# A change to a kernel

A Trainium2 kernel in Tile for eight cores. Each change is traced through the code before it is run; then its result is given, and at the end why.

## The inputs

From the reference program:

~~~python
D_MODEL = 1024
BATCH = 1
SEQ = 1024
DEPTH = 1
N_BRANCHES = 4
MIX_W = D_MODEL // 4
N_GROUPS = 4
GROUP_W = MIX_W // N_GROUPS
POOL_WINDOWS = (2, 4, 8, 16)
SHORT_CONV_K = 3
CONFORMER_CONV_K = 31
CHUNK = 128
COL_POOL = 0
COL_SCONV = MIX_W
COL_CONF = 4 * MIX_W
COL_GMLP = 6 * MIX_W
COL_GATE = 8 * MIX_W
IN_COLS = COL_GATE + N_BRANCHES * D_MODEL
MEM_LEN = 256
N_XA_HEADS = 4
XA_HEAD_DIM = D_MODEL // N_XA_HEADS
N_EXPERTS = 16
N_EXPERT_GROUPS = 4
EXPERTS_PER_GROUP = N_EXPERTS // N_EXPERT_GROUPS
GROUP_SCORE_TOPK = 2
TOP_K = 2
D_EXPERT = D_MODEL // 4
ALPHA = (2 * DEPTH) ** 0.25
BETA = (8 * DEPTH) ** -0.25
LN_EPS = 1e-5
kernel_name = 'hybrid_gated_pool_conv_gmlp_xattn_grouped_moe'
~~~

The reference program's inputs, by name, type and shape, before any split over the cores:

~~~text
x: bfloat16 [1, 1024, 1024]
mem: bfloat16 [1, 256, 1024]
w_in: bfloat16 [1, 1024, 6144]
b_gate: bfloat16 [1, 4096]
pool_w: bfloat16 [1, 4, 64, 64]
pool_scale: bfloat16 [1, 256]
sc_conv_w: bfloat16 [1, 3, 256]
cf_conv_w: bfloat16 [1, 31, 256]
cf_ln_g: bfloat16 [1, 256]
cf_ln_b: bfloat16 [1, 256]
gm_ln_g: bfloat16 [1, 256]
gm_ln_b: bfloat16 [1, 256]
gm_ws: bfloat16 [1, 4, 128, 128]
gm_bs: bfloat16 [1, 4, 128]
w_branch: bfloat16 [1, 4, 256, 1024]
w_out: bfloat16 [1, 1024, 1024]
ln1_g: bfloat16 [1, 1024]
ln1_b: bfloat16 [1, 1024]
xa_wq: bfloat16 [1, 1024, 1024]
xa_wkv: bfloat16 [1, 1024, 2048]
xa_wo: bfloat16 [1, 1024, 1024]
ln2_g: bfloat16 [1, 1024]
ln2_b: bfloat16 [1, 1024]
router_w: bfloat16 [1024, 16]
router_b: bfloat16 [16]
moe_w_gu: bfloat16 [1, 16, 1024, 512]
moe_w_down: bfloat16 [1, 16, 256, 1024]
ln3_g: bfloat16 [1, 1024]
ln3_b: bfloat16 [1, 1024]
~~~

## The kernel

This version passes the check below. Parts that the changes do not touch are left out, as marked.

~~~python
import numpy as np
from contextlib import ExitStack
import concourse.bass as bass
from concourse import mybir
from concourse.libnrt import PhysicalAddress, get_dma_mask_from_physical, logical_to_physical_core_id
from concourse.kernels.custom_comms.operand import DstId, remote_transfer
from concourse.replica_groups import get_hbm_peer
F32 = mybir.dt.float32
BF16 = mybir.dt.bfloat16
ACT = mybir.ActivationFunctionType
ALU = mybir.AluOpType
AX = mybir.AxisListType
POOL = mybir.EngineType.Pool
NCORES = 8
TOK = 128
D = 1024
HALO = 32
TH = TOK + HALO
TP = TH + TOK
NE = 16
CAP = 48
EPS = 1e-5
ALPHA = 2.0 ** 0.25
A2 = 2.0 * ALPHA
GROUPS = [list(range(8))]
def input_shard_spec():
    return {}
def _tables():
    import ml_dtypes
    per = np.ones((8, 128, 35), np.float32)
    for h in range(2):
        for p in range(128):
            win = (2, 4, 8, 16)[h * 2 + p // 64]
            per[:, p, h * 17 + 16] = 1.0 / win
            for t in range(16):
                per[0, p, h * 17 + t] = win / min(t + 1, win)
    per[0, :, 34] = 0.0
# ... lines 38 to 48 stand in the diff
def kernel(tc, ins, outs):
    nc = tc.nc
    out = outs[0]
    V = nc.vector
    per_np, cst_np = _tables()
    per_d = nc.inline_tensor(per_np, name="per_tab")
    cst_d = nc.inline_tensor(cst_np, name="cst_tab")
    x = ins["x"][0]
    w_in = ins["w_in"][0].rearrange("(k p) n -> p k n", p=128)
    def wview(ap):
        return ap.rearrange("(k p) n -> p k n", p=128)
    def after(dma, dep):
        tc.add_manual_dep(dma.ins, dep.ins.name,
                          mybir.DependencyInfo(mybir.DependencyClass.Sync, mybir.DependencyReason.DATA),
                          reason="load order")
    def pair_send(cc, sem, dst, src):
        for arm in tc.SwitchCoreId([POOL], n=128):
            peer = get_hbm_peer(arm.pa)
            cc.remote_dma_fused([remote_transfer(dst_ids=[DstId(rid=peer.peer_routing_id, pnc=peer.peer_pid)],
                                                 dma_engine_mask=peer.peer_dma_mask, remote_sem=sem.sem, src=src, dst=dst)])
        cc.wait_inc(sem, 16, acquire=[dst])
    pid = nc.sync.partition_id()
    half = nc.sync.snap(pid % 2)
    prow = nc.sync.snap((pid + 7) % 8)
    peer = nc.sync.snap((pid + 1 + (pid % 2) * 6) % 8)
    with (
        tc.sbuf_pool(name="const", bufs=1) as cp,
        tc.sbuf_pool(name="wts", bufs=1) as wp,
        tc.sbuf_pool(name="act", bufs=1) as ap,
        tc.sbuf_pool(name="small", bufs=3) as sp,
        tc.psum_pool(name="ps", bufs=4) as ps,
        tc.psum_pool(name="psb", bufs=2) as psb,
        ExitStack() as ctx,
    ):
        def pst(shape, dt=F32):
            return ps.tile(shape, dt, tag="ps", name="ps")
        def pbig():
            return psb.tile([128, 1024], F32, tag="pb", name="pb")
        early = ExitStack()
        ep = early.enter_context(tc.sbuf_pool(name="early", bufs=1))
        es = early.enter_context(tc.sbuf_pool(name="esm", bufs=2))
        xo = ap.tile([128, D], BF16, name="xo")
# ... lines 91 to 103 stand in the diff
        memt = ep.tile([128, 2, D], BF16, name="memt")
# ... lines 105 to 111 stand in the diff
        l1b = cp.tile([128, 2, D], BF16, name="l1b")
        wbr = ep.tile([128, 4, 2, 512], BF16, name="wbr")
# ... lines 114 to 126 stand in the diff
            return t
        vpos = {"cf": 0, "sc": 62, "bg": 68, "cf_ln_g": 0, "cf_ln_b": 2, "pool_scale": 4, "gm_bs": 6,
                "ln1_g": 10, "ln1_b": 18, "ln2_g": 26, "ln2_b": 34}
        def vcol(nm, i):
            return vc2[:, vpos[nm] + i:vpos[nm] + i + 1]
        def scw(i):
            return vc1[:, 62 + i:63 + i]
        def rstd_of(mv, eps):
            ve = sp.tile([128, 1], F32, tag="ve", name="ve")
            V.tensor_scalar(ve[:], mv[:, 1:2], eps, None, ALU.add)
            rs = sp.tile([128, 1], F32, tag="rs", name="rs")
# ... lines 138 to 144 stand in the diff
        nc.scalar.dma_start(out=vr1[0:62, :], in_=ins["cf_conv_w"][0].rearrange("k (h c) -> (k h) c", c=128))
        nc.scalar.dma_start(out=vr1[62:68, :], in_=ins["sc_conv_w"][0].rearrange("k (h c) -> (k h) c", c=128))
        nc.sync.dma_start(out=xh[:], in_=x[bass.ds(prow * TOK + (TOK - HALO), HALO), :])
        nc.sync.dma_start(out=xo[:], in_=x[bass.ds(pid * TOK, TOK), :])
        nc.sync.dma_start(out=per[:], in_=per_d[bass.ds(pid, 1), :, :].rearrange("a p t -> (a p) t"))
        w_cf = load_in(1024, 2)
        nc.sync.dma_start(out=bgr[:],
                          in_=ins["b_gate"][0].rearrange("(b h r c) -> h b r c", b=4, h=2, c=128)[bass.ds(half, 1)]
# ... lines 153 to 156 left out
        nc.sync.dma_start(out=xp[:], in_=x[bass.ds(peer * TOK, TOK), :])
        wgt = [load_gate(0)]
        nc.sync.dma_start(out=memt[:], in_=ins["mem"][0].rearrange("(a p) d -> p a d", p=128))
        for nm, n in (("cf_ln_g", 2), ("cf_ln_b", 2), ("pool_scale", 2)):
            nc.gpsimd.dma_start(out=vr2[vpos[nm]:vpos[nm] + n, :], in_=v128(ins[nm][0]))
        nc.gpsimd.dma_start(out=vr2[6:10, :], in_=ins["gm_bs"][0])
# ... lines 163 to 166 left out
        ones1 = cp.tile([1, 128], BF16, name="ones1")
# ... lines 168 to 170 left out
        bd = cp.tile([128, 2, 128], BF16, name="bd")
# ... lines 172 to 197 left out
        cc = cca.enter_context(tc.collective(replica_groups=GROUPS, shared_outs=[kv[:], brP[:], mgR[:]], sems=3))
        s_kv, s_br, s_mg = cc.sems
        last_mm = [None]
        def proj2(wt, c, n=TH):
            p_ = pst([128, 2, n])
# ... lines 203 to 208 left out
        pa = proj2(w_cf, 0)
# ... lines 210 to 221 left out
        mv2 = sp.tile([128, 2], F32, tag="mv", name="mv")
# ... lines 223 to 236 left out
        nc.gpsimd.affine_select(wsm[:], ws_in[:], pattern=[[0, 4], [-1, 128]], compare_op=ALU.is_ge, fill=0.0,
                                base=0, channel_multiplier=1)
# ... lines 239 to 259 left out
        after(nc.sync.dma_start(out=wk[:], in_=kvw[:, :, bass.ds(pid * 128, 128)]), got_s2)
        after(nc.sync.dma_start(out=wv[:], in_=kvw[:, :, bass.ds(pid * 128 + 1024, 128)]), got_s2)
        wgt.append(load_gate(1, got_s2))
        for nm in ("ln1_g", "ln1_b", "ln2_g", "ln2_b"):
# ... lines 264 to 267 left out
        brT = ep.tile([128, 4, 2, 128], BF16, name="brT")
        st = sp.tile([128, 6], F32, tag="st", name="st")
        mv = sp.tile([128, 2], F32, tag="mv", name="mv")
        V.bn_stats(st[:], pcv[:])
        V.bn_aggr(mv[:], st[:])
        rs = rstd_of(mv, 4.0 * EPS)
# ... lines 274 to 283 left out
        for g in range(4):
            s_ = slice(g * 64, (g + 1) * 64)
# ... lines 286 to 316 left out
        s4 = ep.tile([128, 2, TH], F32, name="s4")
        s8 = ep.tile([128, TH], F32, name="s8")
        S = ep.tile([128, 2, 128], F32, name="S")
        pl = ep.tile([128, 2, 128], BF16, name="pl")
        V.tensor_tensor(s2[:, :, 1:TH], zp[:, :, 1:TH], zp[:, :, 0:TH - 1], ALU.add)
        nc.scalar.copy(S[0:64, 0, :], s2[0:64, 0, 32:160])
        V.tensor_tensor(s4[:, :, 3:TH], s2[:, :, 3:TH], s2[:, :, 1:TH - 2], ALU.add)
        nc.scalar.copy(S[64:128, 0, :], s4[64:128, 0, 32:160])
        V.tensor_tensor(s8[:, 7:TH], s4[:, 1, 7:TH], s4[:, 1, 3:TH - 4], ALU.add)
        nc.scalar.copy(S[0:64, 1, :], s8[0:64, 32:160])
        V.tensor_tensor(S[64:128, 1, :], s8[64:128, 32:160], s8[64:128, 24:152], ALU.add)
        perv = per[:, 0:34].rearrange("p (h t) -> p h t", h=2)
        V.tensor_tensor(S[:, :, 0:16], S[:, :, 0:16], perv[:, :, 0:16], ALU.mult)
        pa_ = pst([128, 2, 128])
        for h in range(2):
            V.scalar_tensor_tensor(pl[:, h], S[:, h], per[:, h * 17 + 16:h * 17 + 17], zp[:, h, 32:160], ALU.mult, ALU.subtract)
        pp_ = pst([128, 8, 128], BF16)
# ... lines 334 to 343 stand in the diff
            gt = ep.tile([128, 4, 256], F32, name="gt%d" % b)
            for jj in range(0, 4, 2):
                pg = pst([128, 2, 256])
                for j in range(2):
                    c = (jj + j) * 128
                    for k in range(8):
                        mm = nc.tensor.matmul(pg[:, j, :], lhsT=wg[:, k, c:c + 128], rhs=xT[:, k, HALO:TP],
                                              start=k == 0, stop=k == 7)
                for j in range(2):
                    i = b * 4 + jj + j
# ... lines 354 to 363 stand in the diff
                pm = pst([128, 4, 128], BF16)
                for j in range(4):
                    nc.tensor.transpose(pm[:, j, :], memt[:, a, bass.ts(k + j, 128)], ident)
                V.tensor_copy(memT[:, k:k + 4, a * 128:(a + 1) * 128], pm[:])
        kvs = ep.tile([128, 512], BF16, name="kvs")
        pk = pst([128, 256])
# ... lines 370 to 372 left out
        pv = pst([128, 2, 128])
        for a in range(2):
            for k in range(8):
                nc.tensor.matmul(pv[:, a, :], lhsT=memT[:, k, a * 128:(a + 1) * 128], rhs=wv[:, k, :], start=k == 0, stop=k == 7)
        V.tensor_copy(kvs[:, 256:512], pv[:].rearrange("p a c -> p (a c)"))
        cc.remote_dma_broadcast_einops(kv[:], kvs[:], remote_sem=s_kv, repeat="R p f -> S p R f")
        cc.wait_inc(s_kv, 16, acquire=[kv[:]])
# ... lines 380 to 414 stand in the diff
            sl = slice(n * 512, (n + 1) * 512)
# ... lines 416 to 457 stand in the diff
                V.bn_stats(st[:, n, :], pb_[:, n * 512:(n + 1) * 512])
            mv = sp.tile([128, 2], F32, tag="mv", name="mv")
            V.bn_aggr(mv[:], st[:].rearrange("p a b -> p (a b)"))
# ... lines 461 to 498 stand in the diff
        ssum = sp.tile([128, 4], F32, tag="ssum", name="ssum")
# ... lines 500 to 548 stand in the diff
        nc.gpsimd.memset(onesf[:], 1.0)
        rwf = lp.tile([128, 8, NE], F32, name="rwf")
        nc.gpsimd.tensor_copy(rwf[:], rw[:])
        rwg = lp.tile([128, 8, NE], F32, name="rwg")
        o = vpos["ln2_g"]
        nc.gpsimd.tensor_tensor(rwg[:], rwf[:], vc2[:, o:o + 8].rearrange("p (k o) -> p k o", o=1).to_broadcast([128, 8, NE]), ALU.mult)
        prb = pst([1, NE])
        for k in range(8):
# ... lines 557 to 709 stand in the diff
~~~

## The check

Each version is built for the chip and then run in the instruction-level simulator with its race detector on. The run must end, and the outputs must be finite and agree with the reference within bounds. A version can fail by a data race, a semaphore race, a deadlock, NaN or inf, wrong values, a read of memory that it has not written, or a refusal by the build. The simulator fills memory that was never written with NaN and refuses most reads of bytes that still belong to an earlier tile. Tile gives a tile its slot at its first write; tiles of one tag take their slots in the order in which the code first writes them, while other ready work may be reordered; a deadlock over slots is found when the kernel is built.

## Change 1, to the kernel above

~~~diff
--- before.py
+++ after.py
@@ -38,11 +38,13 @@
     tri = np.zeros((128, 128), np.float32)
     for t in range(128):
         tri[:t, t] = 1.0
-    iota = np.tile(np.arange(CAP, dtype=np.float32), (128, 1))
+        tri[t, t] = -128.0
+    iota = np.tile(np.arange(CAP, dtype=np.float32) - 128.0, (128, 1))
+    low = np.tile(np.tril(np.ones((4, 4), np.float32), -1).reshape(1, 16), (128, 1))
     ident = np.eye(128, dtype=np.float32)
     hi = np.float32(ml_dtypes.bfloat16(A2))
     lo = np.float32(A2) - hi
-    cst = np.concatenate([ident, ident * hi, ident * lo, tri, iota], axis=1).astype(ml_dtypes.bfloat16)
+    cst = np.concatenate([ident, ident * hi, ident * lo, tri, iota, low], axis=1).astype(ml_dtypes.bfloat16)
     return per, cst
 def _phys(lg, slot):
     return logical_to_physical_core_id(lg, slot, trn_type="TRN2")
@@ -91,13 +93,14 @@
         xh = ep.tile([HALO, D], BF16, name="xh")
         xp = ep.tile([128, D], BF16, name="xp")
         per = cp.tile([128, 35], F32, name="per")
-        cst = cp.tile([128, 512 + CAP], BF16, name="cst")
+        cst = cp.tile([128, 528 + CAP], BF16, name="cst")
         vr1 = cp.tile([68, 128], BF16, name="vr1")
         bgr = cp.tile([16, 128], BF16, name="bgr")
         vr2 = cp.tile([10, 128], BF16, name="vr2")
         vr3 = cp.tile([32, 128], BF16, name="vr3")
         ident, idhi, idlo, tri, iota = (cst[:, 0:128], cst[:, 128:256], cst[:, 256:384], cst[:, 384:512],
                                         cst[:, 512:512 + CAP])
+        low = cst[:, 512 + CAP:528 + CAP]
         ws_in = cp.tile([128, 4, 128], BF16, name="ws_in")
         pw_in = cp.tile([128, 2, 64], BF16, name="pw_in")
         gmrow = cp.tile([1, 512], BF16, name="gmrow")
@@ -105,7 +108,8 @@
         wk = ep.tile([128, 8, 128], BF16, name="wk")
         wv = ep.tile([128, 8, 128], BF16, name="wv")
         kvw = wview(ins["xa_wkv"][0])
-        wout = wp.tile([128, 8, D], BF16, name="wout")
+        wout = wp.tile([128, 8, D], BF16, name="wout", tag="wout")
+        wq = wp.tile([128, 8, D], BF16, name="wq", tag="wq")
         kv = ap.tile([128, 8, 512], BF16, name="kv")
         brP = ap.tile([128, 4, 2, 128], BF16, name="brP")
         mgR = ap.tile([128, 4, 128], BF16, name="mgR")
@@ -114,13 +118,13 @@
         def v128(ap_):
             return ap_.rearrange("(r c) -> r c", c=128)
         def load_in(c0, parts=1):
-            t = ep.tile([128, 8, 512], BF16, name="w%d" % c0)
+            t = ep.tile([128, 8, 512], BF16, name="w%d" % c0, tag="w%d" % c0)
             n = 8 // parts
             for q in range(parts):
                 nc.sync.dma_start(out=t[:, q * n:q * n + n, :], in_=w_in[:, q * n:q * n + n, c0:c0 + 512])
             return t
         def load_gate(b, dep=None):
-            t = ep.tile([128, 8, 512], BF16, name="wg%d" % b)
+            t = ep.tile([128, 8, 512], BF16, name="wg%d" % b, tag=("wg0", "wg1", "w1024", "w1536")[b])
             d = nc.sync.dma_start(out=t[:], in_=w_in[:, :, bass.ds(half * 512 + (2048 + b * 1024), 512)])
             if dep is not None:
                 after(d, dep)
@@ -138,7 +142,7 @@
             nc.gpsimd.tensor_tensor(rs[:], ve[:], mhalf[:], ALU.pow)
             return rs
         cca = ctx.enter_context(ExitStack())
-        ordered = cca.enter_context(ExitStack())
+        ordered = ctx.enter_context(ExitStack())
         ordered.enter_context(tc.manual_schedule(engines={mybir.EngineType.PE, mybir.EngineType.DVE,
                                                           mybir.EngineType.Activation, mybir.EngineType.SP}))
         nc.scalar.dma_start(out=cst[:], in_=cst_d[:, :])
@@ -334,10 +338,6 @@
         for k in range(8):
             nc.tensor.transpose(pp_[:, k, :], xp[:, bass.ts(k, 128)], ident)
         nc.scalar.copy(xT[:, :, TH:TP], pp_[:])
-        for h in range(2):
-            nc.tensor.matmul(pa_[:, h, :], lhsT=bd[:, h, :], rhs=pl[:, h, :], start=True, stop=True)
-            last_br = nc.scalar.activation(brT[:, 0, h, :], pa_[:, h, :], ACT.Identity, scale=vcol("pool_scale", h))
-        pair_send(cc, s_br, brP[:], brT[:])
         gts = []
         def gate(b):
             wg = wgt[b]
@@ -354,10 +354,34 @@
                     nc.scalar.activation(gt[:, jj + j, :], pg[:, j, :], ACT.Tanh, scale=0.5, bias=hbg[:, i:i + 1])
             gts.append(gt)
             return mm
+        macc = [ep.tile([128, 4, 128], F32, name="macc%d" % s) for s in range(2)]
+        mgO = ap.tile([128, 4, 128], BF16, name="mgO")
+        mgP = ap.tile([128, 4, 128], BF16, name="mgP")
+        def term(b, s):
+            br, mg = ((brT, mgO), (brP, mgP))[s]
+            pt = pst([128, 4, 128])
+            for j in range(4):
+                for k in range(2):
+                    nc.tensor.matmul(pt[:, j, :], lhsT=wbr[:, b, k, j * 128:(j + 1) * 128], rhs=br[:, b, k, :],
+                                     start=k == 0, stop=k == 1)
+            gsl = gts[b][:, :, s * 128:(s + 1) * 128]
+            if b == 0:
+                V.scalar_tensor_tensor(macc[s][:], gsl, 1.0, pt[:], ALU.add, ALU.mult)
+            else:
+                tm = es.tile([128, 4, 128], F32, tag="tm", name="tm")
+                V.scalar_tensor_tensor(tm[:], gsl, 1.0, pt[:], ALU.add, ALU.mult)
+                if b < 3:
+                    nc.gpsimd.tensor_tensor(macc[s][:], macc[s][:], tm[:], ALU.add)
+                else:
+                    V.tensor_tensor(mg[:], macc[s][:], tm[:], ALU.add)
         g0 = gate(0)
-        wgt.append(load_gate(3, g0))
+        for h in range(2):
+            nc.tensor.matmul(pa_[:, h, :], lhsT=bd[:, h, :], rhs=pl[:, h, :], start=True, stop=True)
+            nc.scalar.activation(brT[:, 0, h, :], pa_[:, h, :], ACT.Identity, scale=vcol("pool_scale", h))
+        pair_send(cc, s_br, brP[:], brT[:])
         for b in range(4):
             after(nc.sync.dma_start(out=wbr[:, b], in_=ins["w_branch"][0][b].rearrange("(k p) n -> p k n", p=128)[:, :, bass.ds(half * 512, 512)]), g0)
+        wgt.append(load_gate(3, g0))
         memT = ep.tile([128, 8, 256], BF16, name="memT")
         for a in range(2):
             for k in range(0, 8, 4):
@@ -380,35 +404,23 @@
         vps4 = pst([128, 32], BF16)
         nc.tensor.transpose(vps4[:], vr3[:], ident[:32, :32])
         V.tensor_copy(vc2[:, 10:42], vps4[:])
-        gate(1)
+        wov = ins["w_out"][0].rearrange("(k p) n -> p k n", p=128)
+        wqv, wov2 = wview(ins["xa_wq"][0]), wview(ins["xa_wo"][0])
+        g1 = gate(1)
+        after(nc.sync.dma_start(out=wout[:, 0:4, :], in_=wov[:, bass.ds(half * 4, 4), :]), g1)
+        after(nc.sync.dma_start(out=wout[:, 4:8, :], in_=wov[:, bass.ds(((pid + 1) % 2) * 4, 4), :]), g1)
+        term(0, 0)
         g2 = gate(2)
-        wov = ins["w_out"][0].rearrange("(k p) n -> p k n", p=128)
-        after(nc.sync.dma_start(out=wout[:, 0:4, :], in_=wov[:, bass.ds(half * 4, 4), :]), g2)
-        after(nc.sync.dma_start(out=wout[:, 4:8, :], in_=wov[:, bass.ds(((pid + 1) % 2) * 4, 4), :]), g2)
+        after(nc.sync.dma_start(out=wq[:, :, 0:512], in_=wqv[:, :, 0:512]), g2)
+        term(0, 1)
+        term(1, 0)
+        term(1, 1)
         gate(3)
-        mgO = ap.tile([128, 4, 128], BF16, name="mgO")
-        mgP = ap.tile([128, 4, 128], BF16, name="mgP")
-        for s, br, mg in ((1, brP, mgP), (0, brT, mgO)):
-            macc = es.tile([128, 4, 128], F32, tag="macc", name="macc")
-            for b in range(4):
-                pt = pst([128, 4, 128])
-                for j in range(4):
-                    for k in range(2):
-                        nc.tensor.matmul(pt[:, j, :], lhsT=wbr[:, b, k, j * 128:(j + 1) * 128], rhs=br[:, b, k, :],
-                                         start=k == 0, stop=k == 1)
-                gsl = gts[b][:, :, s * 128:(s + 1) * 128]
-                if b == 0:
-                    V.scalar_tensor_tensor(macc[:], gsl, 1.0, pt[:], ALU.add, ALU.mult)
-                else:
-                    tm = es.tile([128, 4, 128], F32, tag="tm", name="tm")
-                    V.scalar_tensor_tensor(tm[:], gsl, 1.0, pt[:], ALU.add, ALU.mult)
-                    if b < 3:
-                        nc.gpsimd.tensor_tensor(macc[:], macc[:], tm[:], ALU.add)
-                    else:
-                        V.tensor_tensor(mg[:], macc[:], tm[:], ALU.add)
-            if s:
-                ordered.close()
-                pair_send(cc, s_mg, mgR[:], mgP[:])
+        term(2, 1)
+        term(2, 0)
+        term(3, 1)
+        term(3, 0)
+        pair_send(cc, s_mg, mgR[:], mgP[:])
         cca.close()
         pb1 = pbig()
         for n in range(2):
@@ -416,42 +428,35 @@
             nc.tensor.matmul(pb1[:, sl], lhsT=idhi, rhs=xo[:, sl], start=True, stop=False)
             nc.tensor.matmul(pb1[:, sl], lhsT=idlo, rhs=xo[:, sl], start=False, stop=False)
             for k in range(4):
-                nc.tensor.matmul(pb1[:, sl], lhsT=mgO[:, k, :], rhs=wout[:, k, sl], start=False, stop=False)
+                own_mg = nc.tensor.matmul(pb1[:, sl], lhsT=mgO[:, k, :], rhs=wout[:, k, sl], start=False, stop=False)
+        after(nc.sync.dma_start(out=wq[:, :, 512:1024], in_=wqv[:, :, 512:1024]), own_mg)
         for n in range(2):
             sl = slice(n * 512, (n + 1) * 512)
             for k in range(4):
-                mm = nc.tensor.matmul(pb1[:, sl], lhsT=mgR[:, k, :], rhs=wout[:, 4 + k, sl], start=False, stop=k == 3)
-                if n == 0 and k == 0:
-                    got_mg = mm
+                nc.tensor.matmul(pb1[:, sl], lhsT=mgR[:, k, :], rhs=wout[:, 4 + k, sl], start=False, stop=k == 3)
         early.close()
-        late = ctx.enter_context(tc.sbuf_pool(name="late", bufs=1, reuse_waits="tile"))
-        lp = mp = late
-        wq = lp.tile([128, 8, D], BF16, name="wq", tag="wq")
+        lp = ctx.enter_context(tc.sbuf_pool(name="late", bufs=1, reuse_waits="tile"))
         wo = lp.tile([128, 8, D], BF16, name="wo", tag="wo")
-        wqv, wov2 = wview(ins["xa_wq"][0]), wview(ins["xa_wo"][0])
-        for n in range(2):
-            after(nc.sync.dma_start(out=wq[:, :, n * 512:(n + 1) * 512], in_=wqv[:, :, n * 512:(n + 1) * 512]), got_mg)
-        for i, nm in enumerate(("ln1_g", "ln1_b")):
-            after(nc.sync.dma_start(out=l1b[:, i, :], in_=ins[nm][0].partition_broadcast(128)), got_mg)
-        after(nc.sync.dma_start(out=wo[:], in_=wov2), got_mg)
         wgu = lp.tile([128, 2, 8, 512], BF16, name="wgu")
         wdn = lp.tile([128, 2, 2, D], BF16, name="wdn")
         rw = lp.tile([128, 8, NE], BF16, name="rw")
         rb = lp.tile([1, NE], BF16, name="rb")
         l2b = lp.tile([128, 2, D], BF16, name="l2b")
         l3b = lp.tile([128, 2, D], BF16, name="l3b")
-        late_loads = [
-            nc.sync.dma_start(out=rw[:], in_=wview(ins["router_w"])),
-            nc.sync.dma_start(out=rb[:], in_=ins["router_b"].rearrange("(a n) -> a n", a=1)),
-            nc.sync.dma_start(out=wgu[:], in_=ins["moe_w_gu"][0][bass.ds(pid * 2, 2), :, :].rearrange("e (k p) n -> p e k n", p=128)),
-            nc.sync.dma_start(out=wdn[:], in_=ins["moe_w_down"][0][bass.ds(pid * 2, 2), :, :].rearrange("e (k p) n -> p e k n", p=128)),
-        ]
+        gu_d = ins["moe_w_gu"][0]
+        dn_d = ins["moe_w_down"][0]
+        for i, nm in enumerate(("ln1_g", "ln1_b")):
+            nc.sync.dma_start(out=l1b[:, i, :], in_=ins[nm][0].partition_broadcast(128))
+        nc.sync.dma_start(out=wo[:], in_=wov2)
+        nc.sync.dma_start(out=rw[:], in_=wview(ins["router_w"]))
+        nc.sync.dma_start(out=rb[:], in_=ins["router_b"].rearrange("(a n) -> a n", a=1))
         for i, nm in enumerate(("ln2_g", "ln2_b")):
-            late_loads.append(nc.sync.dma_start(out=l2b[:, i, :], in_=ins[nm][0].partition_broadcast(128)))
+            nc.sync.dma_start(out=l2b[:, i, :], in_=ins[nm][0].partition_broadcast(128))
+        for e in range(2):
+            nc.sync.dma_start(out=wgu[:, e], in_=gu_d[bass.ds(pid * 2 + e, 1), :, :].rearrange("e (k p) n -> p (e k) n", p=128))
+        nc.sync.dma_start(out=wdn[:], in_=dn_d[bass.ds(pid * 2, 2), :, :].rearrange("e (k p) n -> p e k n", p=128))
         for i, nm in enumerate(("ln3_g", "ln3_b")):
-            late_loads.append(nc.sync.dma_start(out=l3b[:, i, :], in_=ins[nm][0].partition_broadcast(128)))
-        for d in late_loads:
-            after(d, got_mg)
+            nc.sync.dma_start(out=l3b[:, i, :], in_=ins[nm][0].partition_broadcast(128))
         def ln_stats(pb_, eps):
             st = sp.tile([128, 2, 6], F32, tag="lst", name="lst")
             for n in range(2):
@@ -461,38 +466,34 @@
             rs = rstd_of(mv, eps)
             nb = sp.tile([128, 1], F32, tag="nb", name="nb")
             V.scalar_tensor_tensor(nb[:], mv[:, 0:1], -1.0, rs[:], ALU.mult, ALU.mult)
-            def norm(o):
-                nc.scalar.activation(o[:, 0:512], pb_[:, 0:512], ACT.Identity, scale=rs[:], bias=nb[:])
-                V.tensor_scalar(o[:, 512:1024], pb_[:, 512:1024], mv[:, 0:1], rs[:], ALU.subtract, ALU.mult)
-            return norm
-        def affine_rows(xf, lb, hi, lo):
-            G = nc.gpsimd
-            for n in range(2):
-                sl = slice(n * 512, (n + 1) * 512)
-                G.tensor_tensor(xf[:, sl], xf[:, sl], lb[:, 0, sl], ALU.mult)
-                G.tensor_tensor(xf[:, sl], xf[:, sl], lb[:, 1, sl], ALU.add)
-                G.tensor_copy(hi[:, sl], xf[:, sl])
-                if lo is not None:
-                    G.tensor_tensor(lo[:, sl], xf[:, sl], hi[:, sl], ALU.subtract)
-        norm1 = ln_stats(pb1, 4.0 * EPS)
+            return mv, rs, nb
+        def norm_act(o, pb_, n, ln):
+            sl = slice(n * 512, (n + 1) * 512)
+            nc.scalar.activation(o[:, sl], pb_[:, sl], ACT.Identity, scale=ln[1][:], bias=ln[2][:])
+        def norm_dve(o, pb_, n, ln):
+            sl = slice(n * 512, (n + 1) * 512)
+            V.tensor_scalar(o[:, sl], pb_[:, sl], ln[0][:, 0:1], ln[1][:], ALU.subtract, ALU.mult)
+        ln1 = ln_stats(pb1, 4.0 * EPS)
         x1n = lp.tile([128, D], BF16, name="x1n")
-        norm1(x1n)
+        norm_act(x1n, pb1, 0, ln1)
+        norm_dve(x1n, pb1, 1, ln1)
         x1T = lp.tile([128, 8, 128], BF16, name="x1T")
-        for k in range(0, 8, 4):
-            p_ = pst([128, 4, 128], BF16)
-            for j in range(4):
-                nc.tensor.transpose(p_[:, j, :], x1n[:, bass.ts(k + j, 128)], ident)
-            for j in range(4):
-                kk = k + j
-                if j % 2:
-                    nc.scalar.activation(x1T[:, kk, :], p_[:, j, :], ACT.Identity, scale=vcol("ln1_g", kk), bias=vcol("ln1_b", kk))
-                else:
-                    V.tensor_scalar(x1T[:, kk, :], p_[:, j, :], vcol("ln1_g", kk), vcol("ln1_b", kk), ALU.mult, ALU.add)
+        pT = [pst([128, 4, 128], BF16) for _ in range(2)]
+        for k in range(8):
+            nc.tensor.transpose(pT[k // 4][:, k % 4, :], x1n[:, bass.ts(k, 128)], ident)
+        for k in range(4):
+            nc.scalar.activation(x1T[:, k, :], pT[0][:, k, :], ACT.Identity, scale=vcol("ln1_g", k), bias=vcol("ln1_b", k))
+            V.tensor_scalar(x1T[:, 4 + k, :], pT[1][:, k, :], vcol("ln1_g", 4 + k), vcol("ln1_b", 4 + k), ALU.mult, ALU.add)
+        warm2 = cp.tile([1, 1], F32, name="warm2")
+        nc.scalar.activation(warm2[:], x1T[0:1, 3, 0:1], ACT.Exp, scale=0.0)
         x1f = lp.tile([128, D], F32, name="x1f")
-        norm1(x1f)
         x1hi = lp.tile([128, D], BF16, name="x1hi")
         x1lo = lp.tile([128, D], BF16, name="x1lo")
-        affine_rows(x1f, l1b, x1hi, x1lo)
+        for n in range(2):
+            norm_act(x1f, pb1, n, ln1)
+        for n in range(2):
+            sl = slice(n * 512, (n + 1) * 512)
+            nc.gpsimd.tensor_tensor(x1f[:, sl], x1f[:, sl], l1b[:, 0, sl], ALU.mult)
         qT = lp.tile([128, 8, 128], BF16, name="qT")
         psc = pbig()
         nmx = sp.tile([128, 4], F32, tag="nmx", name="nmx")
@@ -500,49 +501,73 @@
         rsum = sp.tile([128, 4], F32, tag="rsum", name="rsum")
         ex = lp.tile([128, 4, 256], BF16, name="ex")
         PT = lp.tile([128, 8, 128], BF16, name="PT")
-        for h in range(4):
+        oT = lp.tile([128, 8, 128], BF16, name="oT")
+        pb2 = pbig()
+        def q_(h):
             pq = pst([128, 2, 128])
             for j in range(2):
                 c = (2 * h + j) * 128
                 for k in range(8):
                     nc.tensor.matmul(pq[:, j, :], lhsT=wq[:, k, c:c + 128], rhs=x1T[:, k, :], start=k == 0, stop=k == 7)
-            nc.any.tensor_copy(qT[:, 2 * h:2 * h + 2, :], pq[:])
+            V.tensor_scalar(qT[:, 2 * h:2 * h + 2, :], pq[:], 1.0 / 16.0, None, ALU.mult)
+        def s_(h):
+            hs, cs_ = slice(h, h + 1), slice(h * 256, (h + 1) * 256)
             for j in range(2):
-                nc.tensor.matmul(psc[:, h * 256:(h + 1) * 256], lhsT=qT[:, 2 * h + j, :], rhs=kv[:, 2 * h + j, 0:256],
-                                 start=j == 0, stop=j == 1)
+                nc.tensor.matmul(psc[:, cs_], lhsT=qT[:, 2 * h + j, :], rhs=kv[:, 2 * h + j, 0:256], start=j == 0, stop=j == 1)
+            V.tensor_reduce(nmx[:, hs], psc[:, cs_], AX.X, ALU.max, negate=True)
+            nc.scalar.activation(ex[:, h, :], psc[:, cs_], ACT.Exp, bias=nmx[:, hs], accum_out=ssum[:, hs])
+        def sm_(h):
             hs = slice(h, h + 1)
-            nc.vector.tensor_reduce(nmx[:, hs], psc[:, h * 256:(h + 1) * 256], AX.X, ALU.max, negate=True)
-            nc.vector.tensor_scalar(nmx[:, hs], nmx[:, hs], 1.0 / 16.0, None, ALU.mult)
-            nc.scalar.activation(ex[:, h, :], psc[:, h * 256:(h + 1) * 256], ACT.Exp, scale=1.0 / 16.0,
-                                 bias=nmx[:, hs], accum_out=ssum[:, hs])
-            nc.vector.tensor_scalar(ssum[:, hs], ssum[:, hs], ALPHA, None, ALU.mult)
-            nc.vector.reciprocal(rsum[:, hs], ssum[:, hs])
-            nc.vector.tensor_scalar(ex[:, h, :], ex[:, h, :], rsum[:, hs], None, ALU.mult)
+            V.reciprocal(rsum[:, hs], ssum[:, hs])
+            V.tensor_scalar(ex[:, h, :], ex[:, h, :], rsum[:, hs], 1.0 / ALPHA, ALU.mult, ALU.mult)
+        def t_(h):
             pp = pst([128, 2, 128], BF16)
             for a in range(2):
                 nc.tensor.transpose(pp[:, a, :], ex[:, h, a * 128:(a + 1) * 128], ident)
-            nc.any.tensor_copy(PT[:, 2 * h:2 * h + 2, :], pp[:])
-        oT = lp.tile([128, 8, 128], BF16, name="oT")
-        for h in range(4):
+            nc.scalar.copy(PT[:, 2 * h:2 * h + 2, :], pp[:])
+        def o_(h):
             po = pst([128, 2, 128])
             for j in range(2):
                 for a in range(2):
                     nc.tensor.matmul(po[:, j, :], lhsT=kv[:, 2 * h + j, 256 + a * 128:384 + a * 128],
                                      rhs=PT[:, 2 * h + a, :], start=a == 0, stop=a == 1)
-            nc.any.tensor_copy(oT[:, 2 * h:2 * h + 2, :], po[:])
-        pb2 = pbig()
+            V.tensor_copy(oT[:, 2 * h:2 * h + 2, :], po[:])
+        def hi_(n):
+            sl = slice(n * 512, (n + 1) * 512)
+            nc.scalar.copy(x1hi[:, sl], x1f[:, sl])
+            nc.gpsimd.tensor_tensor(x1lo[:, sl], x1f[:, sl], x1hi[:, sl], ALU.subtract)
+        q_(0)
+        q_(1)
+        s_(0)
+        q_(2)
+        sm_(0)
+        s_(1)
+        t_(0)
+        q_(3)
+        sm_(1)
+        s_(2)
+        hi_(0)
+        t_(1)
+        o_(0)
+        sm_(2)
+        s_(3)
+        hi_(1)
+        t_(2)
+        o_(1)
+        sm_(3)
         for n in range(2):
             sl = slice(n * 512, (n + 1) * 512)
-            nc.tensor.matmul(pb2[:, sl], lhsT=ident, rhs=x1hi[:, sl], start=True, stop=False)
+            nc.tensor.matmul(pb2[:, sl], lhsT=ones1[:], rhs=l1b[0:1, 1, sl], start=True, stop=False)
+            nc.tensor.matmul(pb2[:, sl], lhsT=ident, rhs=x1hi[:, sl], start=False, stop=False)
             nc.tensor.matmul(pb2[:, sl], lhsT=ident, rhs=x1lo[:, sl], start=False, stop=False)
+            if n == 0:
+                t_(3)
+                o_(2)
+        o_(3)
+        for n in range(2):
+            sl = slice(n * 512, (n + 1) * 512)
             for k in range(8):
                 nc.tensor.matmul(pb2[:, sl], lhsT=oT[:, k, :], rhs=wo[:, k, sl], start=False, stop=k == 7)
-        norm2 = ln_stats(pb2, EPS / (ALPHA * ALPHA))
-        x2f = lp.tile([128, D], F32, name="x2f")
-        norm2(x2f)
-        x2n = lp.tile([128, D], BF16, name="x2n")
-        nc.gpsimd.tensor_copy(x2n[:, 0:512], x2f[:, 0:512])
-        nc.gpsimd.tensor_copy(x2n[:, 512:1024], x2f[:, 512:1024])
         identf = lp.tile([128, 128], F32, name="identf")
         nc.gpsimd.tensor_copy(identf[:], ident)
         onesf = lp.tile([1, 128], F32, name="onesf")
@@ -557,153 +582,161 @@
             nc.tensor.matmul(prb[:], lhsT=vcol("ln2_b", k), rhs=rwf[:, k, :], start=k == 0, stop=k == 7)
         crow = lp.tile([1, NE], F32, name="crow")
         V.tensor_tensor(crow[:], prb[:], rb[:], ALU.add)
+        ln2 = ln_stats(pb2, EPS / (ALPHA * ALPHA))
+        x2f = lp.tile([128, D], F32, name="x2f")
+        norm_act(x2f, pb2, 0, ln2)
+        norm_dve(x2f, pb2, 1, ln2)
         x2nT = lp.tile([128, 8, 128], F32, name="x2nT")
-        for k in range(0, 8, 4):
-            p_ = pst([128, 4, 128])
-            for j in range(4):
-                nc.tensor.transpose(p_[:, j, :], x2f[:, bass.ts(k + j, 128)], identf[:])
-            if k:
-                nc.scalar.copy(x2nT[:, k:k + 4, :], p_[:])
-            else:
-                V.tensor_copy(x2nT[:, k:k + 4, :], p_[:])
+        pT = [pst([128, 4, 128]) for _ in range(2)]
+        for k in range(8):
+            nc.tensor.transpose(pT[k // 4][:, k % 4, :], x2f[:, bass.ts(k, 128)], identf[:])
+        nc.scalar.copy(x2nT[:, 0:4, :], pT[0][:])
+        V.tensor_copy(x2nT[:, 4:8, :], pT[1][:])
+        x2n = lp.tile([128, D], BF16, name="x2n")
+        nc.scalar.copy(x2n[:], x2f[:])
         plg = pst([128, NE])
+        nc.tensor.matmul(plg[:], lhsT=onesf[:], rhs=crow[:], start=True, stop=False)
         for k in range(8):
-            nc.tensor.matmul(plg[:], lhsT=x2nT[:, k, :], rhs=rwg[:, k, :], start=k == 0, stop=False)
-        nc.tensor.matmul(plg[:], lhsT=onesf[:], rhs=crow[:], start=False, stop=True)
-        x2b = lp.tile([128, D], BF16, name="x2b")
-        affine_rows(x2f, l2b, x2b, None)
+            nc.tensor.matmul(plg[:], lhsT=x2nT[:, k, :], rhs=rwg[:, k, :], start=False, stop=k == 7)
         e_ = sp.tile([128, NE], F32, tag="e_", name="e_")
         nc.scalar.activation(e_[:], plg[:], ACT.Exp, scale=-1.0)
         V.tensor_scalar(e_[:], e_[:], 1.0, None, ALU.add)
         sc = lp.tile([128, 4, 4], F32, name="sc")
         V.reciprocal(sc[:].rearrange("p g e -> p (g e)"), e_[:])
-        cmpt = lp.tile([128, 4, 4, 4], F32, name="cmpt")
-        rank = lp.tile([128, 4, 4], F32, name="rank")
-        for i in range(4):
-            V.tensor_tensor(cmpt[:, :, i, i:4], sc[:, :, i:4], sc[:, :, i:i + 1].to_broadcast([128, 4, 4 - i]), ALU.is_gt)
-            if i:
-                V.tensor_tensor(cmpt[:, :, i, 0:i], sc[:, :, 0:i], sc[:, :, i:i + 1].to_broadcast([128, 4, i]), ALU.is_ge)
-        V.tensor_reduce(rank[:], cmpt[:], AX.X, ALU.add)
-        top = lp.tile([128, 4, 4], F32, name="top")
-        V.tensor_scalar(top[:], rank[:], 1.5, None, ALU.is_lt)
+        warm3 = cp.tile([1, 1], F32, name="warm3")
+        nc.scalar.activation(warm3[:], e_[0:1, 0:1], ACT.Silu)
+        def rank(v, g, name):
+            d_ = lp.tile([128, g, 4, 4], F32, name="d" + name)
+            t_ = lp.tile([128, g, 4, 4], F32, name="t" + name)
+            r_ = lp.tile([128, g, 4], F32, name="r" + name)
+            V.tensor_tensor(d_[:], v.rearrange("p g (o j) -> p g o j", o=1).to_broadcast([128, g, 4, 4]),
+                            v.rearrange("p g (i o) -> p g i o", o=1).to_broadcast([128, g, 4, 4]), ALU.subtract)
+            lw = low.rearrange("p (o i j) -> p o i j", o=1, i=4).to_broadcast([128, g, 4, 4])
+            V.scalar_tensor_tensor(t_[:], d_[:], 0.0, lw, ALU.is_equal, ALU.mult)
+            V.scalar_tensor_tensor(t_[:], d_[:], 0.0, t_[:], ALU.is_gt, ALU.add)
+            V.tensor_reduce(r_[:], t_[:], AX.X, ALU.add)
+            return r_
+        rk = rank(sc[:], 4, "e")
         vals = lp.tile([128, 4, 4], F32, name="vals")
-        V.tensor_tensor(vals[:], top[:], sc[:], ALU.mult)
-        gs = lp.tile([128, 4], F32, name="gs")
-        V.tensor_reduce(gs[:], vals[:], AX.X, ALU.add)
-        gc = lp.tile([128, 4, 4], F32, name="gc")
-        for i in range(4):
-            V.tensor_tensor(gc[:, i, i:4], gs[:, i:4], gs[:, i:i + 1].to_broadcast([128, 4 - i]), ALU.is_gt)
-            if i:
-                V.tensor_tensor(gc[:, i, 0:i], gs[:, 0:i], gs[:, i:i + 1].to_broadcast([128, i]), ALU.is_ge)
-        gr = lp.tile([128, 4], F32, name="gr")
-        V.tensor_reduce(gr[:], gc[:], AX.X, ALU.add)
-        gsel = lp.tile([128, 4], F32, name="gsel")
-        V.tensor_scalar(gsel[:], gr[:], 0.5, None, ALU.is_lt)
-        sel = lp.tile([128, 4, 4], BF16, name="sel")
-        V.tensor_tensor(sel[:], top[:], gsel[:].rearrange("p (g o) -> p g o", o=1).to_broadcast([128, 4, 4]), ALU.mult)
-        comb = lp.tile([128, 16], F32, name="comb")
-        cs = sp.tile([128, 1], F32, tag="cs", name="cs")
-        V.tensor_tensor(comb[:].rearrange("p (g e) -> p g e", g=4), sel[:], sc[:], ALU.mult)
-        V.tensor_reduce(cs[:], comb[:], AX.X, ALU.add)
-        V.tensor_scalar(cs[:], cs[:], ALPHA, None, ALU.mult)
-        V.reciprocal(cs[:], cs[:])
-        V.tensor_scalar(comb[:], comb[:], cs[:], None, ALU.mult)
+        V.scalar_tensor_tensor(vals[:], rk[:], 1.5, sc[:], ALU.is_lt, ALU.mult)
+        gs = lp.tile([128, 1, 4], F32, name="gs")
+        V.tensor_reduce(gs[:, 0, :], vals[:], AX.X, ALU.add)
+        gr = rank(gs[:], 1, "g")
+        cu = lp.tile([128, 4, 4], F32, name="cu")
+        V.scalar_tensor_tensor(cu[:], gr[:, 0, :].rearrange("p (g o) -> p g o", o=1).to_broadcast([128, 4, 4]), 0.5, vals[:],
+                               ALU.is_lt, ALU.mult)
+        sel = lp.tile([128, NE], BF16, name="sel")
+        cuf = cu[:].rearrange("p g e -> p (g e)")
+        V.tensor_scalar(sel[:], cuf, 0.0, None, ALU.is_gt)
         ppos = pst([128, NE])
-        nc.tensor.matmul(ppos[:], lhsT=tri, rhs=sel[:].rearrange("p g e -> p (g e)"), start=True, stop=True)
-        pos = lp.tile([128, NE], F32, name="pos")
-        V.tensor_scalar(pos[:], sel[:].rearrange("p g e -> p (g e)"), -1000.0, 1000.0, ALU.mult, ALU.add)
-        V.tensor_tensor(pos[:], pos[:], ppos[:], ALU.add)
-        S1 = lp.tile([128, NE, CAP], BF16, name="S1")
-        V.tensor_tensor(S1[:], iota.rearrange("p (o j) -> p o j", o=1).to_broadcast([128, NE, CAP]),
-                        pos[:].rearrange("p (e o) -> p e o", o=1).to_broadcast([128, NE, CAP]), ALU.is_equal)
-        if True:
-            xs = mp.tile([128, 8, 8, 2 * CAP], BF16, name="xs", tag="snd")
-            xr = mp.tile([128, 8, 8, 2, CAP], BF16, name="xr", tag="rcv")
+        nc.tensor.matmul(ppos[:], lhsT=tri, rhs=sel[:], start=True, stop=True)
+        S1 = [lp.tile([128, 8, CAP], BF16, name="S1%d" % e) for e in range(2)]
+        pposv = ppos[:].rearrange("p (c e o) -> p e c o", e=2, o=1)
+        for e in range(2):
+            V.tensor_tensor(S1[e][:], iota.rearrange("p (o j) -> p o j", o=1).to_broadcast([128, 8, CAP]),
+                            pposv[:, e].to_broadcast([128, 8, CAP]), ALU.is_equal)
+        xs = [lp.tile([128, 8, 8, CAP], BF16, name="xs%d" % e) for e in range(2)]
+        xr = [lp.tile([128, 8, 8, CAP], BF16, name="xr%d" % e) for e in range(2)]
+        yr = lp.tile([128, 2, 8, 512], BF16, name="yr", tag="wo")
+        allo = wp.tile([128, 7, D], BF16, name="allo", tag="wq")
+        ccb = ctx.enter_context(ExitStack())
+        cc = ccb.enter_context(tc.collective(replica_groups=GROUPS, sems=5,
+                                             shared_outs=[xr[0][:], xr[1][:], yr[:], allo[:]]))
+        s_x, s_y, s_o = cc.sems[0:2], cc.sems[2:4], cc.sems[4]
+        for e in range(2):
             for k in range(8):
-                for n in range(2):
-                    p_ = pst([128, 4, 2 * CAP])
-                    nc.tensor.matmul(p_[:], lhsT=x2n[:, bass.ts(k, 128)], rhs=S1[:, n * 8:(n + 1) * 8, :], start=True, stop=True)
-                    if n:
-                        nc.scalar.activation(xs[:, n * 4:n * 4 + 4, k, :], p_[:], ACT.Identity,
-                                             scale=vcol("ln2_g", k), bias=vcol("ln2_b", k))
-                    else:
-                        V.tensor_scalar(xs[:, n * 4:n * 4 + 4, k, :], p_[:], vcol("ln2_g", k), vcol("ln2_b", k), ALU.mult, ALU.add)
-            with tc.collective(replica_groups=GROUPS, shared_outs=[xr[:]], sems=1) as cc:
-                (recv,) = cc.sems
-                cc.remote_dma_broadcast_einops(xr[:].rearrange("p r k e c -> p r (k e c)"), xs[:].rearrange("p s k c -> p s (k c)"),
-                                               remote_sem=recv, rearrange="R p S f -> S p R f")
-                cc.wait_inc(recv, 16, acquire=[xr[:]])
-            G0 = lp.tile([128, NE, 64], BF16, name="G0")
-            nc.gpsimd.memset(G0[:], 0.0)
-            nc.gpsimd.tensor_tensor(G0[:, :, 0:CAP], S1[:], comb[:].rearrange("p (e o) -> p e o", o=1).to_broadcast([128, NE, CAP]), ALU.mult)
-            G = lp.tile([128, 8, 128], BF16, name="G")
+                p_ = pst([128, 8, CAP])
+                nc.tensor.matmul(p_[:], lhsT=x2n[:, bass.ts(k, 128)], rhs=S1[e][:], start=True, stop=True)
+                if k % 2:
+                    nc.scalar.activation(xs[e][:, :, k, :], p_[:], ACT.Identity, scale=vcol("ln2_g", k), bias=vcol("ln2_b", k))
+                else:
+                    V.tensor_scalar(xs[e][:, :, k, :], p_[:], vcol("ln2_g", k), vcol("ln2_b", k), ALU.mult, ALU.add)
+            cc.remote_dma_broadcast_einops(xr[e][:].rearrange("p r k c -> p r (k c)"), xs[e][:].rearrange("p s k c -> p s (k c)"),
+                                           remote_sem=s_x[e], rearrange="R p S f -> S p R f")
+            cc.wait_inc(s_x[e], 16, acquire=[xr[e][:]])
+        x2b = lp.tile([128, D], BF16, name="x2b")
+        for n in range(2):
+            sl = slice(n * 512, (n + 1) * 512)
+            nc.gpsimd.tensor_tensor(x2b[:, sl], x2f[:, sl], l2b[:, 0, sl], ALU.mult)
+        csum = sp.tile([128, 1], F32, tag="cs", name="cs")
+        V.tensor_reduce(csum[:], cuf, AX.X, ALU.add)
+        V.tensor_scalar(csum[:], csum[:], ALPHA, None, ALU.mult)
+        V.reciprocal(csum[:], csum[:])
+        comb = lp.tile([128, NE], F32, name="comb")
+        V.tensor_scalar(comb[:], cuf, csum[:], None, ALU.mult)
+        combv = comb[:].rearrange("p (c e o) -> p e c o", e=2, o=1)
+        G0 = lp.tile([128, 2, 8, 2, 64], BF16, name="G0")
+        G = lp.tile([128, 2, 8, 128], BF16, name="G")
+        nc.gpsimd.memset(G0[:], 0.0)
+        for e in range(2):
+            for h in range(2):
+                V.tensor_tensor(G0[:, e, :, h, 0:CAP], S1[e][:], combv[:, e].to_broadcast([128, 8, CAP]), ALU.mult)
             for c in range(0, 8, 4):
                 pgt = pst([128, 4, 128], BF16)
                 for j in range(4):
-                    nc.tensor.transpose(pgt[:, j, :], G0[:, 2 * (c + j):2 * (c + j) + 2, :].rearrange("p e j -> p (e j)"), ident)
-                nc.any.tensor_copy(G[:, c:c + 4, :], pgt[:])
-            hT = mp.tile([128, 2, 2, 8, 64], BF16, name="hT")
-            nc.gpsimd.memset(hT[:, :, :, :, CAP:64], 0.0)
-            for e in range(2):
+                    nc.tensor.transpose(pgt[:, j, :], G0[:, e, c + j].rearrange("p h j -> p (h j)"), ident)
+                V.tensor_copy(G[:, e, c:c + 4, :], pgt[:])
+        pf = pbig()
+        for n in range(2):
+            sl = slice(n * 512, (n + 1) * 512)
+            nc.tensor.matmul(pf[:, sl], lhsT=ones1[:], rhs=l2b[0:1, 1, sl], start=True, stop=False)
+            nc.tensor.matmul(pf[:, sl], lhsT=ident, rhs=x2b[:, sl], start=False, stop=False)
+        hT = lp.tile([128, 2, 2, 8, 64], BF16, name="hT")
+        nc.gpsimd.memset(hT[:], 0.0)
+        ysd = wp.tile([128, 2, 8, 512], BF16, name="ysd", tag="wout")
+        for e in range(2):
+            for f in range(2):
+                pg = pst([128, 8, CAP])
+                pu = pst([128, 8, CAP])
+                for k in range(8):
+                    nc.tensor.matmul(pg[:], lhsT=wgu[:, e, k, f * 128:f * 128 + 128], rhs=xr[e][:, :, k, :], start=k == 0, stop=k == 7)
+                for k in range(8):
+                    nc.tensor.matmul(pu[:], lhsT=wgu[:, e, k, 256 + f * 128:384 + f * 128], rhs=xr[e][:, :, k, :], start=k == 0, stop=k == 7)
+                sg = sp.tile([128, 8, CAP], F32, tag="sg", name="sg")
+                nc.scalar.activation(sg[:], pg[:], ACT.Silu)
+                V.tensor_tensor(hT[:, e, f, :, 0:CAP], sg[:], pu[:], ALU.mult)
+            for r_ in range(8):
+                p_ = pst([128, 512])
                 for f in range(2):
-                    pg = pst([128, 8, CAP])
-                    pu = pst([128, 8, CAP])
-                    for k in range(8):
-                        nc.tensor.matmul(pg[:], lhsT=wgu[:, e, k, f * 128:f * 128 + 128], rhs=xr[:, :, k, e, :], start=k == 0, stop=k == 7)
-                    for k in range(8):
-                        nc.tensor.matmul(pu[:], lhsT=wgu[:, e, k, 256 + f * 128:384 + f * 128], rhs=xr[:, :, k, e, :], start=k == 0, stop=k == 7)
-                    sg = sp.tile([128, 8, CAP], F32, tag="sg", name="sg")
-                    nc.scalar.activation(sg[:], pg[:], ACT.Silu)
-                    V.tensor_tensor(hT[:, e, f, :, 0:CAP], sg[:], pu[:], ALU.mult)
-            ysd = mp.tile([128, 8, D], BF16, name="ysd", tag="wq")
-            yr = mp.tile([128, 8, D], BF16, name="yr")
-            for r_ in range(8):
-                for n in range(2):
-                    p_ = pst([128, 512])
-                    for f in range(2):
-                        for e in range(2):
-                            nc.tensor.matmul(p_[e * 64:e * 64 + 64, :], lhsT=hT[:, e, f, r_, :],
-                                             rhs=wdn[:, e, f, n * 512:(n + 1) * 512], start=f == 0, stop=f == 1)
-                    if n:
-                        V.tensor_copy(ysd[:, r_, 512:1024], p_[:])
-                    else:
-                        nc.scalar.copy(ysd[:, r_, 0:512], p_[:])
-            with tc.collective(replica_groups=GROUPS, shared_outs=[yr[:]], sems=1) as cc:
-                (recv,) = cc.sems
-                cc.remote_dma_broadcast_einops(yr[:], ysd[:], remote_sem=recv, rearrange="R p S f -> S p R f")
-                cc.wait_inc(recv, 16, acquire=[yr[:]])
-            pf = pbig()
-            for n in range(2):
-                sl = slice(n * 512, (n + 1) * 512)
-                nc.tensor.matmul(pf[:, sl], lhsT=ident, rhs=x2b[:, sl], start=True, stop=False)
-                for c in range(8):
-                    nc.tensor.matmul(pf[:, sl], lhsT=G[:, c, :], rhs=yr[:, c, sl], start=False, stop=c == 7)
-            norm3 = ln_stats(pf, EPS / (ALPHA * ALPHA))
-            x3n = lp.tile([128, D], BF16, name="x3n")
-            norm3(x3n)
-            of = lp.tile([128, D], BF16, name="of")
-            V.tensor_tensor(of[:], x3n[:], l3b[:, 0, :], ALU.mult)
-            V.tensor_tensor(of[:], of[:], l3b[:, 1, :], ALU.add)
-            allo = mp.tile([128, 7, D], BF16, name="allo", tag="wo")
-            V.memset(allo[:, 0:4], 0.0)
-            nc.gpsimd.memset(allo[:, 4:7], 0.0)
-            with tc.collective(replica_groups=GROUPS, shared_outs=[allo[:]], sems=1) as cc:
-                (recv,) = cc.sems
-                for arm in tc.SwitchCoreId([POOL], n=512):
-                    rank = arm.logical % 8
-                    slot = arm.node_id_4
-                    base = arm.logical - rank
-                    if rank:
-                        to = _phys(base, slot)
-                        pa = PhysicalAddress.from_phys(to)
-                        cc.remote_dma_fused([remote_transfer(
-                            dst_ids=[DstId(rid=pa.rid, pnc=pa.pnc)],
-                            dma_engine_mask=get_dma_mask_from_physical(arm.pa.phys, to),
-                            remote_sem=recv.sem, src=of[:], dst=allo[:, rank - 1, :])])
-                    else:
-                        n = sum(bin(get_dma_mask_from_physical(_phys(base + r_, slot), arm.pa.phys)).count("1")
-                                for r_ in range(1, 8))
-                        cc.wait_entry_barrier(synchronizes=[of[:]])
-                        cc.wait_inc(recv, n, acquire=[allo[:]])
-            nc.scalar.dma_start(out=out[0][0:128, :], in_=of[:])
-            nc.sync.dma_start(out=out[0][128:1024, :].rearrange("(r p) f -> p r f", p=128), in_=allo[:])
+                    for h in range(2):
+                        nc.tensor.matmul(p_[h * 64:h * 64 + 64, :], lhsT=hT[:, e, f, r_, :],
+                                         rhs=wdn[:, e, f, h * 512:(h + 1) * 512], start=f == 0, stop=f == 1)
+                if r_ % 2:
+                    V.tensor_copy(ysd[:, e, r_, :], p_[:])
+                else:
+                    nc.scalar.copy(ysd[:, e, r_, :], p_[:])
+            cc.remote_dma_broadcast_einops(yr[:, e], ysd[:, e], remote_sem=s_y[e], rearrange="R p S f -> S p R f")
+            cc.wait_inc(s_y[e], 16, acquire=[yr[:, e]])
+        for e in range(2):
+            for c in range(8):
+                for h in range(2):
+                    hs = slice(h * 64, h * 64 + 64)
+                    nc.tensor.matmul(pf[:, h * 512:(h + 1) * 512], lhsT=G[hs, e, c, :], rhs=yr[hs, e, c, :],
+                                     start=False, stop=e == 1 and c == 7)
+        ln3 = ln_stats(pf, EPS / (ALPHA * ALPHA))
+        x3n = lp.tile([128, D], BF16, name="x3n")
+        of = lp.tile([128, D], BF16, name="of")
+        norm_act(x3n, pf, 0, ln3)
+        norm_dve(x3n, pf, 1, ln3)
+        for n in (1, 0):
+            sl = slice(n * 512, (n + 1) * 512)
+            V.tensor_tensor(of[:, sl], x3n[:, sl], l3b[:, 0, sl], ALU.mult)
+            V.tensor_tensor(of[:, sl], of[:, sl], l3b[:, 1, sl], ALU.add)
+        for arm in tc.SwitchCoreId([POOL], n=512):
+            rank_ = arm.logical % 8
+            slot = arm.node_id_4
+            base = arm.logical - rank_
+            if rank_:
+                to = _phys(base, slot)
+                pa = PhysicalAddress.from_phys(to)
+                cc.remote_dma_fused([remote_transfer(
+                    dst_ids=[DstId(rid=pa.rid, pnc=pa.pnc)],
+                    dma_engine_mask=get_dma_mask_from_physical(arm.pa.phys, to),
+                    remote_sem=s_o.sem, src=of[:], dst=allo[:, rank_ - 1, :])])
+            else:
+                n = sum(bin(get_dma_mask_from_physical(_phys(base + r_, slot), arm.pa.phys)).count("1")
+                        for r_ in range(1, 8))
+                cc.wait_inc(s_o, n, acquire=[allo[:]])
+        nc.scalar.dma_start(out=out[0][0:128, :], in_=of[:])
+        nc.sync.dma_start(out=out[0][128:1024, :].rearrange("(r p) f -> p r f", p=128), in_=allo[:])
+        ccb.close()
~~~

### Trace

1. Hunks in order.
   - `_tables`: `tri` gains a diagonal of -128, `iota` is shifted by -128, and `low` (16 columns) is added. `cst` grows to 528+CAP columns.
   - `wout` and `wq` become tagged tiles of pool `wts`. Gate weights 2 and 3 take tags `w1024` and `w1536`.
   - `ordered` now lasts to the end, so PE, DVE, ACT and SP stay in program order.
   - The pool-branch matmuls move after `gate(0)`. `term(b, s)` interleaves with the gates, using two `macc` tiles and the rotating `tm`.
   - `got_mg` and its dependencies go. `own_mg` gates the second half of `wq`.
   - Attention becomes `q_/s_/sm_/t_/o_`, and the LN1 and LN2 biases of the residual rows enter by `ones1` matmuls.
   - Ranking is rewritten with `rank`. `S1`, `xs` and `xr` are split by expert.
   - One collective `ccb` covers `xr[0]`, `xr[1]`, `yr`, `allo` with five semaphores. The memsets of `allo` and `wait_entry_barrier` are gone.

2. Constants. For a selected token t with c earlier selections, `ppos` = c - 128. For an unselected one it is c, at least 0. `iota` runs from -128 to -81, so only selected tokens with c below 48 match. These integers are exact in bf16. The slice `cst[:, 512 + CAP:528 + CAP]` is filled by the unchanged full DMA. This closes.

3. Ranking. `d_[g,i,j] = v[j] - v[i]`, and `low[i,j]` is 1 for j < i. The rank is therefore the count of greater values plus earlier equals, as in the old `is_gt`/`is_ge` pair. For i=0 no tie counts; for i=3 ties with 0 to 2 count. `vals` keeps ranks 0 and 1, and `cu` keeps the best group. `sel` is `cu > 0`, and a sigmoid is positive. The broadcast operand has at most three free dims; the Trainium skill speaks of a 4-D operand layout, so no limit is seen to be broken.

4. Weight tags. Gate 2 in `w1024` waits for the last reader of `w_cf`; the lines that call `load_gate(2)` are left out. Gate 3 is issued after `g0`, and its shape [128, 8, 512] matches. Could SP block on it while PE needs a later SP load? `wbr` for `term(0, 0)` is issued before `load_gate(3, g0)`, and `wout` waits `g1`, which precedes its first reader. No cycle appears in the printed lines.

5. `term` trips. `term(0,0)` and `term(0,1)` write `macc[0]` and `macc[1]`. `term(1,0)` takes the first `tm`, `term(1,1)` the second, and `term(2,1)` waits for the Pool add of the first. That Pool add waits only for earlier DVE work and for the peer's `brT`, sent before. `term(3,1)` writes `mgP` and `term(3,0)` writes `mgO`, both before `pair_send`. No lock.

6. PSUM slots. Tag `pb`: `pb1`, `psc`, then `pb2` waits for `pb1`, whose last readers are the two `norm_act(x1f, ...)` issued earlier on ACT. `pf` waits for `psc`, last read by the fourth Exp. Tag `ps` with four slots: `pq0, pq1, pq2, pp0`, then `pq3` reuses `pq0`, read by DVE in `q_(0)`. Last trips `po2`, `po3` reuse banks read by earlier copies. All readers precede the waiting writer in their own queues.

7. Attention arithmetic. `qT` is scaled by 1/16, `nmx` is the negated maximum, and `ex` is scaled by 1/(ALPHA·sum). `psc` groups of heads 0 and 1 share a bank, but head 0's group is closed before head 1's start. Its clearing of bits costs nothing, as the PSUM page says that only bits are cleared.

8. Space. Late pool: weights about 48 KiB, attention tiles 20, router about 12.5, `xs` plus `xr` 24, the rest about 20, so about 124 KiB. `wts` is 32, `act` 19.5, others below 20. With the late pool open this is under 208 KiB.

9. Expert output. `p_[h*64:h*64+64]` takes output half h, and `hT` is fully zeroed before the 48 columns are written. `G` holds each row twice, at partitions 0 to 63 and 64 to 127. The final matmuls with `hs` write bank 0 from row tile 0 and bank 1 from row tile 64. The PSUM page warns of two row tiles in one bank; here each has its own. For e=0,c=0 and e=1,c=7 the flags continue the group opened by `ones1`.

10. Collective `ccb`. `xr`, `yr` and `allo` are declared before the first send. `yr` takes the `wo` slot, last read by the `pb2` matmuls, and `allo` the `wq` slot, last read in `q_(3)`. Each semaphore is used once and awaited for 16, or n on rank 0. Rank 0 has already sent under this collective, so the dropped entry wait has a plausible substitute.

11. Who writes `allo` before `nc.sync.dma_start(out=out[0][128:1024, :]..., in_=allo[:])`? The old writers were `V.memset(allo[:, 0:4], 0.0)` and `nc.gpsimd.memset(allo[:, 4:7], 0.0)` on every core. Now the only writers are `dst=allo[:, rank_ - 1, :]` from ranks 1 to 7. `to = _phys(base, slot)` names rank 0 alone, so all seven slabs land there.

12. On rank 3, for instance, the arm with `rank_` nonzero sends `of` and has no wait; nobody sends to rank 3. The final DMA stands outside the switch, so rank 3 reads 7·1024 bf16 per partition of `allo`. Those bytes were last written under the name `wq`, 8·1024 elements in the same slot. They are not fresh NaN, but they are an earlier tile's data, and the check refuses such a read. The listing of `allo` in `shared_outs` moves no bytes to that core.

13. Weighing. Steps 2 to 10 close on the printed lines, apart from the lines left out. Step 12 holds on every schedule for ranks 1 to 7: the removed memsets were the only initialisation there. The doubt is whether the simulator counts the declaration as a write; otherwise the finite stale bytes would go to outputs of cores whose rows were merely zeros before. The forecast is a refused read of another tile's data at the last DMA.

Verdict before the run: it reads memory that it has not written, or goes out of bounds (chance of passing: 42 in 100).

### Result

The version read memory that it had not written, or went out of bounds.

~~~text
concourse.bass_interp.WorkerFailure: Worker process crashed during simulation: 2 (exit code 1), 3 (exit code 1), 4 (exit code 1), 5 (exit code 1), 6 (exit code 1), 7 (exit code 1), 8 (exit code 1)
Worker 2 raised RuntimeError: Attempt to read data for sbuf tensor allo_1500 (id: 154) accessed memory that's potentially conflicting with
- wq_136 (line 112, id: 22)
(The other workers' errors are in this exception's `raised`, and on stderr.)
~~~

## Trying a fix

Step 12 found this: workers 2 to 8 are ranks 1 to 7, `allo_1500` (id 154) is the unwritten receive tile, and `wq_136` (id 22) is its slot's earlier tenant. Every core must write `allo` before `ccb` offers it to peers, so the zeros come before that collective.

~~~diff
--- before.py
+++ after.py
@@ -640,4 +640,6 @@
         yr = lp.tile([128, 2, 8, 512], BF16, name="yr", tag="wo")
         allo = wp.tile([128, 7, D], BF16, name="allo", tag="wq")
+        V.memset(allo[:, 0:4], 0.0)
+        nc.gpsimd.memset(allo[:, 4:7], 0.0)
         ccb = ctx.enter_context(ExitStack())
         cc = ccb.enter_context(tc.collective(replica_groups=GROUPS, sems=5,
~~~

Slabs 0 to 3 and 4 to 6 make all seven, so the last DMA reads zeros on ranks 1 to 7. The memsets wait for `q_(3)`, already issued, so no cycle arises, and no space is added. Opening the collective afterwards should order peers' slabs behind rank 0's zeros, as before the change. The remaining risk is a hidden race or wrong values, since the outputs were never compared. Chance of passing: 80 in 100.

The patched version passed the check.

The run confirms that zeroing `allo` closes the refused read and that no second fault shows in the check; the patched version was not run on a chip. It cures the fault, at the price of one part of the change, the dropped memsets, and of `ccb` opening only behind them. "Every core must write `allo`" is too strong: ranks 1 to 7 lack a writer, while rank 0 receives all seven slabs. "Before `ccb` offers it to peers" is too strong for ranks 1 to 7 as well: no peer sends to them, so there the zeros need only come before the last DMA.

## Why change 1 failed

A read that stands outside a switch runs on every core, so for most reads something on each core, a local instruction or a peer's send, must write the bytes read there as part of the tile that is read, since bytes that still belong to an earlier tile are refused; a peer's send defines them only on the core that it addresses, and a name in `shared_outs` defines none. Before the change `V.memset(allo[:, 0:4], 0.0)` and `nc.gpsimd.memset(allo[:, 4:7], 0.0)` supplied that writer on all cores.

On a chip the DMA would simply copy stale, finite weight bytes into rows 128 to 1023 of seven cores' outputs; rank 0's output is untouched. Whether those rows matter is not shown by the code, and no chip run exists.

The trace in hindsight. The forecast was right, and steps 11 and 12 decided it. Step 13's doubt whether `shared_outs` counts as a write is settled: it does not.

Step 10's "awaited for 16, or n on rank 0" gives the announced totals, 16 outside the switch and n in rank 0's arm; `cc.wait_inc` itself holds no engine here, and later uses of the `acquire=` buffers wait. After the switch the other ranks' count is padded up to n, so their last DMA is released without any bytes having arrived. Its remark on the dropped entry wait, "a plausible substitute", was a guess when made; the patched version also lacks that wait and passes. Step 4 rested on left-out lines.

To carry over. When a memset of a receive buffer is removed, check on every core, not only the receiving one, who writes each byte that a read outside the switch takes.
